# A change to a kernel

A Trainium2 kernel in raw Bass. Each change is traced through the code before it is run; then its result is given, and at the end why.

## The inputs

From the reference program:

~~~python
D_MODEL = 1024
BATCH = 1
SEQ = 256
DEPTH = 2
N_MIXERS = 3
GRID_W = 64
Q_BLOCK = 128
EPS = 1e-6
D_FF = 2816
FFN_RES = 0.5
DIFF_HEAD_DIM = 64
DIFF_HEADS = D_MODEL // (2 * DIFF_HEAD_DIM)
ROPE_THETA = 500000.0
ROPE_DIMS = DIFF_HEAD_DIM // 4
NA_HEAD_DIM = 64
NA_HEADS = D_MODEL // NA_HEAD_DIM
NA_WIN_H = 8
NA_WIN_W = 16
GQA_HEAD_DIM = 64
GQA_Q_HEADS = D_MODEL // GQA_HEAD_DIM
GQA_KV_HEADS = GQA_Q_HEADS // 4
AXIAL_THETA = 10000.0
N_A = len(range(0, DEPTH, N_MIXERS))
N_B = len(range(1, DEPTH, N_MIXERS))
N_C = len(range(2, DEPTH, N_MIXERS))
DEPTH_2 = 1
HEAD_DIM = 64
N_MOBA_HEADS = 8
N_FOX_HEADS = 8
MOBA_WIDTH = N_MOBA_HEADS * HEAD_DIM
FOX_WIDTH = N_FOX_HEADS * HEAD_DIM
MOBA_BLOCK = 256
MOBA_TOPK = 3
Q_CHUNK = 128
ROPE_DIM = HEAD_DIM // 4
D_FF_2 = 11 * D_MODEL // 4
CONV_WIDTH = 3
NORM_EPS = 1e-6
N_BRANCH = 2
NEG_INF = -1e30
IN_SPLITS = (MOBA_WIDTH, MOBA_WIDTH, MOBA_WIDTH, FOX_WIDTH, FOX_WIDTH, FOX_WIDTH, N_FOX_HEADS, N_BRANCH * D_MODEL)
def setup_inputs(seed=0):
    out = dict(first_inputs(seed))
    for name, value in second_inputs(seed + 1).items():
        if name != "x":
            out[name + "_2"] = value
    return out
def setup_inputs(seed=0):
    import zlib
    import numpy as np
    out = dict(_drawn_inputs(seed))
    spreads = {}
    factors = {'attn_norm_g_2': 8.0,
     'b_forget_2': 8.0,
     'b_gate_2': 5.538,
     'moba_q_norm_g_2': 8.0,
     'moba_k_norm_g_2': 8.0,
     'fox_q_norm_g_2': 8.0,
     'fox_k_norm_g_2': 8.0,
     'ffn_norm_g_2': 6.829,
     'ffn_conv_b_2': 8.0}
    for name, (base, spread) in spreads.items():
        noise = np.random.default_rng([zlib.crc32(name.encode()), seed]).standard_normal(out[name].shape)
        drawn = base * np.exp(spread * noise) if base else spread * noise
        out[name] = __import__('jax').numpy.asarray(drawn.astype(out[name].dtype))
    for name, factor in factors.items():
        out[name] = (out[name] * factor).astype(out[name].dtype)
    return out
~~~

## The kernel

This version passes the check below. Parts that the changes do not touch are left out, as marked.

~~~python
from contextlib import ExitStack
import concourse.bass as bass
from concourse import mybir
F32 = mybir.dt.float32
F32R = mybir.dt.float32r
ALU = mybir.AluOpType
ACT = mybir.ActivationFunctionType
AX_X = mybir.AxisListType.X
P = 128
S = 256
NT = S // P
D = 1024
KT = D // P
F = 2816
FC = 256
NCH = F // FC
# ... lines 17 to 22 left out
HD = 64
GW = 64
GR = S // GW
# ... lines 26 to 28 left out
NAP = 16
# ... lines 30 to 37 left out
def build(nc, x, norm_g, ffn1_wg, ffn1_wu, ffn1_wd, ffn2_wg, ffn2_wu, ffn2_wd, diff_w_in, diff_w_out,
# ... lines 39 to 43 left out
    with ctx:
        def sb(name, shape, dt=F32):
            return ctx.enter_context(nc.sbuf_tensor(name, shape, dt))
        def sem(name):
            return ctx.enter_context(nc.semaphore(name))
# ... lines 49 to 51 left out
        h = sb("h", [P, NT, D])
        xhi = sb("xhi", [P, KT, S], F32R)
        xlo = sb("xlo", [P, KT, S], F32R)
        thi = sb("thi", [P, 2, S], F32R)
        tlo = sb("tlo", [P, 2, S], F32R)
        qkv = sb("qkv", [P, NT, 3 * D])
        qo = sb("qo", [P, 2 * KT * S])
        qT = qo[:, 0:KT * S].rearrange("p (k s) -> p k s", s=S)
        kT = sb("kT", [P, KT, S])
        osb = qo[:, KT * S:].rearrange("p (t c) -> p t c", t=NT)
        kT1 = qo[:, KT * S:].rearrange("p (k s) -> p k s", s=S)
        sqa = sb("sqa", [P, D])
        aux = sb("aux", [P, 8192])
        gpost = sb("gpost", [P, D])
        ex = sb("ex", [P, 3, 2, S])
# ... lines 67 to 70 left out
        o_sb = qkv[:, :, 0:D]
        gA = sb("gA", [P, 96])
        gB = sb("gB", [P, B_END])
        qkg = sb("qkg", [P, 4, HD])
        lamv = sb("lamv", [P, 4, HD])
        lamp = sb("lamp", [P, 2, HD])
# ... lines 77 to 80 left out
        ssy = sb("ssy", [P, NT, 2])
        ry = sb("ry", [P, NT])
        sso = sb("sso", [P, NT, 32])
        ro = sb("ro", [P, NT, 32])
        nmx = sb("nmx", [P, 2, 2])
        rs = sb("rs", [P, NT, 16])
        ri = sb("ri", [P, NT, 16])
        wf = sb("wf", [P, KT, 8])
        wfx = sb("wfx", [P, KT, 16], F32R)
        bfg = sb("bfg", [P, 8])
        lf = sb("lf", [P, 3, NT, 8])
        lf4 = aux[:, 6144:6144 + NT * P].rearrange("p (t c) -> p t c", t=NT)
        cB = aux[:, 6144 + S:6144 + 2 * S]
        cH = thi[:, 0]
        cL = thi[:, 1]
        cR = [(xhi, xlo)[hd // 4][:, UP + hd % 4] for hd in range(8)]
        wgt = sb("wgt", [P, 2])
        cw = sb("cw", [P, 4, 2])
        ident = cst[:, C_ID:C_ID + P]
        rope = cst[:, C_ROPE:C_ROPE + 64].rearrange("p (t c) -> p t c", t=NT)
        caus = cst[:, C_CAUS:C_CAUS + P]
        tri = cst[:, C_TRI:C_TRI + 2 * S].rearrange("p (t c) -> p t c", t=NT)
# ... lines 103 to 108 stand in the diff
        cv2 = qkv[:, 1, 1024:1536].rearrange("p (f c) -> p f c", f=2)
        nab = aux[:, 0:4096].rearrange("p (a w k) -> p a w k", a=8, w=4)
# ... lines 111 to 116 stand in the diff
        bgate = aux[:, 4096:6144]
        head_row = cst[:, C_HEAD:C_HEAD + 8]
        sq4 = [sqa[:]] + [qT[:, 4 * i:4 * i + 4, :].rearrange("p k c -> p (k c)") for i in range(2)] + [sqa[:]]
        thiB, tloB = xhi[:, KT - 2:KT], xlo[:, KT - 2:KT]
        junk = ex[:].rearrange("p a b c -> p (a b c)")[:, 0:D]
        pad = qT[0:64, 0:2, :].rearrange("p k c -> p (k c)")[:, 0:508].rearrange("p (j x) -> p j x", j=4)
        padx = qT[0:64, 2:4, :].rearrange("p k c -> p (k c)")[:, 0:508]
        ps = ctx.enter_context(nc.psum_tensor("ps", [P, 8, 512], F32))
        Y, Z = 0, 4
        scratch = nc.dram_tensor("rpb_scratch", (64, 508), F32, kind="Internal").ap()
        s_dma = [sem(f"unit_landed{i}") for i in range(RING)]
        s_hi = sem("hi_done")
        s_lo = sem("lo_done")
        s_used = sem("unit_used")
        s_cst = sem("ident_landed")
        s_cst2 = sem("consts_landed")
        s_rowsB = sem("rowsB_landed")
        s_yt = sem("y_bank_done")
        s_x = [sem(f"x_landed{i}") for i in range(3)]
        s_rows = sem("first_rows_landed")
        s_rowsA = sem("other_rows_landed")
        s_nh = sem("half_exponent_set")
# ... lines 139 to 148 left out
        s_hc = sem("hidden_ready")
        s_ht = sem("hidden_transposed")
        s_hth = sem("hidden_hi")
# ... lines 152 to 155 left out
        s_qv = sem("chunk_evac_dve")
        s_qr = sem("qkv_ready")
        s_qt = sem("qk_transposed")
        s_qta = sem("qT_ready")
        s_ktv = sem("kT_ready")
        s_kta = sem("kT1_ready")
        s_kz = sem("kT_rest_zero")
        s_sc = sem("scores_done")
        s_mx = sem("max_done")
        s_ex = sem("exp_done")
        s_a = sem("probs_ready")
        s_at = sem("probs_transposed")
        s_ate = sem("probsT_ready")
        s_pv = sem("pv_done")
        s_sq = sem("head_squares")
        s_ss = sem("head_sums")
        s_ro = sem("head_rstd")
        s_v = sem("dve_step")
        s_p = sem("pool_step")
        s_pad = sem("pad_set")
        s_rp = sem("rpb_landed")
        s_scr = sem("scratch_written")
# ... lines 178 to 184 stand in the diff
        s_lsum = sem("lambda_sums")
        s_lexp = sem("lambda_exp")
        s_b2 = sem("block2_small_landed")
        s_aux2 = sem("block2_aux_landed")
        s_wf = sem("forget_weights_landed")
        s_wfh = sem("forget_hi")
        s_wfl = sem("forget_lo")
        s_fz = sem("forget_logits")
        s_fe = sem("forget_act")
        s_fv = sem("forget_dve")
        s_fc = sem("forget_cumsum")
        s_fh = sem("forget_cumsum_hi")
        s_fr = sem("forget_terms_ready")
        s_one = sem("forget_ones_set")
        s_fcv = sem("forget_rows_ready")
        s_sub = sem("sublayer_gain_ready")
        s_g = sem("gate_logits")
        s_sg = sem("gates_ready")
        s_cw = sem("conv_taps")
        s_ug = sem("up_copied")
        s_ut = sem("up_transposed")
        s_c0 = sem("conv_tap2")
# ... lines 207 to 223 left out
        def hi(act, n0, it=0):
            if isinstance(it, int) and n0 + RING * it >= N_UNITS:
# ... lines 226 to 229 left out
            nc.scalar.copy(whi[:, s], raw[:, s]).then_inc(s_hi, 1)
        def lo(dve, n0, it=0):
            if isinstance(it, int) and n0 + RING * it >= N_UNITS:
# ... lines 233 to 236 left out
        def mm3(outs, ahi, alo, s, i, start, stop):
            last = None
            for t in range(NT):
                c = slice(t * P, (t + 1) * P)
# ... lines 241 to 244 left out
        def rounded_first(pe, r, ins, s):
            pe.wait_ge(s_xh, XB[r] + 1)
            for i, (k, outs, start) in enumerate(ins):
                for t in range(NT):
                    c = slice(t * P, (t + 1) * P)
# ... lines 250 to 256 left out
        def rounded_part(pe, n0, r, j, t):
            s, c, o = slot(n0 + j), slice(t * P, (t + 1) * P), ps[:, Y + t]
# ... lines 259 to 265 left out
        def rest_part(pe, n0, r, j, t):
            s, c, o = slot(n0 + j), slice(t * P, (t + 1) * P), ps[:, Y + t]
# ... lines 268 to 271 left out
        def turned(t, k):
            return ps[:, Z + k // 2, (k % 2) * S + t * P:(k % 2) * S + (t + 1) * P]
# ... lines 274 to 297 left out
        def first_of_all(pe, n0, mid):
            def rounded(j, t, part):
                s, c, o = slot(n0 + j), slice(t * P, (t + 1) * P), ps[:, Y + t]
# ... lines 301 to 334 left out
        def held_rows(pe, units, base, r):
            for t in range(NT):
                c = slice(t * P, (t + 1) * P)
# ... lines 338 to 367 left out
        def last_rows(pe, n0, acts, base, ready=None):
            for u in range(2):
                pe.wait_ge(s_lo, RING + n0 + u + 1)
            for idx, u in ((0, 0), (1, 0), (0, 1), (1, 1), (2, 0), (2, 1), (3, 0), (3, 1)):
                t, i = idx // 2, idx % 2
                c = slice(t * P, (t + 1) * P)
# ... lines 374 to 384 left out
        def y_bank(eng, yt, last, idx):
            if idx < 3:
                eng.wait_ge(s_yt, 3 * (yt - 1) + idx + 1)
            else:
                eng.wait_ge(s_used, used(last))
# ... lines 390 to 407 left out
        def split_dve(dve, r, gain, t, b):
            for k in range(4):
                if k % 2 == 0:
                    dve.wait_ge(s_xh, XB[r] + 4 * t + 2 * b + k // 2 + 1)
                c = slice(t * P, (t + 1) * P)
# ... lines 413 to 433 left out
        def gainB(c0):
            return lambda k: gB[:, c0 + k:c0 + k + 1]
# ... lines 436 to 439 left out
        class Steps:
            def __init__(self, eng, s):
                self.eng, self.s, self.n = eng, s, 0
            def done(self, ins):
                ins.then_inc(self.s, 1)
                self.n += 1
                self.eng.wait_ge(self.s, self.n)
# ... lines 447 to 451 left out
        def pre_pool(pool, steps, r):
            pool.wait_ge(s_ssx, 2 * r + 2)
            rstd(steps, rx[:], ssx[:], D).then_inc(s_rx, 1)
# ... lines 455 to 462 left out
        def post_act(act, q, yt, last, factor, r, gain, nq):
            for idx in range(4):
# ... lines 465 to 471 left out
                nc.scalar.activation(sqa[:, i * 512:(i + 1) * 512], ps[:, Y + idx], ACT.Square,
                                     scale=D ** -0.5 / factor, accum_out=ssy[:, t, i:i + 1]).then_inc(s_ssy, 1)
            next_act(act, r, gain, nq, last)
        def zero_pool(pool, m, r):
            pool.wait_ge(s_rx, r + 1)
            nc.gpsimd.memset(kT[HD:P], 0.0).then_inc(s_kz, 1)
            pool.wait_ge(s_kz, 2 * m + 1)
            nc.gpsimd.memset(kT1[0:HD], 0.0).then_inc(s_kz, 1)
            pool.wait_ge(s_kz, 2 * m + 2)
# ... lines 481 to 492 left out
        def post_dve(dve, steps, q, last, r, gain):
            dve.wait_ge(s_gp, 16 * (q + 1))
            for t in range(NT):
                cols = [slice(0, 512), slice(512, 1024)]
# ... lines 497 to 507 left out
        def chunks(eng, n0, body):
            with eng.Fori(0, NCH - 2) as it:
                body(it)
            body(NCH - 2)
# ... lines 512 to 520 left out
        def ffn_sp(sp, n0, wg, wu, wd, gain=None, after=None):
# ... lines 522 to 525 left out
            with sp.Fori(0, NCH - 1) as it:
# ... lines 527 to 532 left out
            for j in range(2):
                down_unit(sp, n0 + 64 + j, 0, wd, (NCH - 1) * FC + j * P)
        def gate_up(pe, n0, it, units=range(UP)):
            for j in units:
                col_unit(pe, n0 + j, it, j, [Z, Z + 1])
        def ffn_pe_with(pe, f, n0, r, turn, early=False, nr=None, mid=None):
            b = 2 * NCH * f
# ... lines 540 to 546 left out
            def body(it, start):
                pe.wait_ge(s_htl, b + 2 * it + 2)
                row_unit(pe, n0 + 8, it, thi[:, 0], tlo[:, 0], Y, start, False)
                turn(it + 1)
                row_unit(pe, n0 + 9, it, thi[:, 1], tlo[:, 1], Y, False, False)
            body(0, True)
            if not early:
                with pe.Fori(1, NCH - 2) as it:
                    gate_up(pe, n0 + 4, it)
                    body(it, False)
                gate_up(pe, n0 + 4, NCH - 2)
                pe.wait_ge(s_htl, b + 2 * NCH - 2)
                row_unit(pe, n0 + 8, NCH - 2, thi[:, 0], tlo[:, 0], Y, False, False)
                turn(NCH - 1)
                held_rows(pe, [(n0 + 63, thi[:, 1], tlo[:, 1], None)] +
                          [(n0 + 64 + j, thiB[:, j], tloB[:, j], (s_htl, b + 2 * NCH - 1 + j)) for j in range(2)], Y, nr)
                return
            with pe.Fori(1, NCH - 1) as it:
                gate_up(pe, n0 + 4, it)
                body(it, False)
            if early:
                keep_warm(pe, 6, ps[:, Z, 0:P])
            pe.wait_ge(s_htl, b + 2 * NCH - 1)
            last_rows(pe, n0 + 64, [(thi[:, j], tlo[:, j]) for j in range(2)], Y, (s_htl, b + 2 * NCH))
        def rows_used(eng, n0, c, j):
# ... lines 572 to 584 stand in the diff
                        ins = nc.tensor.transpose(ps[:, Z + 2 + j, t * P:(t + 1) * P],
                                                  hs[:, t, j * P:(j + 1) * P], ident)
                ins.then_inc(s_ht, 1)
            ffn_pe_with(pe, f, n0, r, hidden_t, nr=nr, mid=mid)
        def ffn_act(act, f, n0, r):
            b = NCH * f
            LAST = NCH - 1
            def swish(last, base=Z):
                act.wait_ge(s_used, used(last))
                for t in range(NT):
                    nc.scalar.activation(silu[:, t], ps[:, base + t, 0:FC], ACT.Silu, scale=rx[:, t:t + 1]).then_inc(s_si, 1)
            def hidden(c, j):
                if j == 0:
                    act.wait_ge(s_ht, b + c + 1)
                if isinstance(c, int) and c == LAST:
# ... lines 600 to 606 stand in the diff
            for j in range(1, UP):
                hi(act, n0 + RING + j)
            hidden(0, 0)
            hidden(0, 1)
            def body(it):
                for j in range(3):
                    hi(act, n0 + RING + 4 + j, it)
                swish(n0 + 7 + RING * it)
                hi(act, n0 + RING + 7, it)
                if not isinstance(it, int):
                    for j in range(2):
                        hi(act, n0 + RING + 8 + j, it)
                    for j in range(2):
                        hidden(it + 1, j)
                    return
                hidden(it + 1, 0)
                hi(act, n0 + RING + 8, it)
                hidden(it + 1, 1)
            chunks(act, n0, body)
        def ffn_dve(dve, f, n0):
            b = NCH * f
            def gated(c, base=Z):
                for t in range(NT):
                    dve.wait_ge(s_si, 2 * b + 2 * c + t + 1)
                    nc.vector.scalar_tensor_tensor(out=hs[:, t], in0=ps[:, base + t, FC:2 * FC], scalar=rx[:, t:t + 1],
                                                   in1=silu[:, t], op0=ALU.mult, op1=ALU.mult).then_inc(s_hc, 1)
            def hidden(c, j):
                dve.wait_ge(s_hth, 2 * b + 2 * c + j + 1)
                if isinstance(c, int) and c == NCH - 1:
# ... lines 636 to 642 stand in the diff
                    for q in range(4):
                        ins = nc.vector.transpose(
                            hT[32 * q:32 * q + 32].rearrange("p j (t c) -> p j t c", t=NT)[:, :, :, 32 * i:32 * i + 32],
                            hs[32 * i:32 * i + 32].rearrange("p t (j c) -> p j t c", j=2)[:, :, :, 32 * q:32 * q + 32])
                if rows[-1] == 3:
# ... lines 648 to 653 stand in the diff
            hidden(0, 1)
            def body(it):
                for j in range(3):
                    lo(dve, n0 + RING + 4 + j, it)
                gated(it + 1)
                lo(dve, n0 + RING + 7, it)
                if not isinstance(it, int):
                    dve.wait_ge(s_hc, 2 * b + 2 * (it + 1) + 2)
                    turn_blocks(it + 1, range(2))
                    lo(dve, n0 + RING + 8, it)
                    turn_blocks(it + 1, range(2, 4))
                    lo(dve, n0 + RING + 9, it)
                    for j in range(2):
                        hidden(it + 1, j)
                    return
                hidden(it + 1, 0)
                lo(dve, n0 + RING + 8, it)
                hidden(it + 1, 1)
            chunks(dve, n0, body)
        def chunk_sp(sp, n0, w, cols):
            for c, c0 in enumerate(cols):
                for j in range(UP):
                    load(sp, n0 + UP * c + j, 0, lambda dst: [
                        (dst[:, i], w[(2 * j + i) * P:(2 * j + i + 1) * P, c0:c0 + 512]) for i in range(2)])
# ... lines 678 to 704 left out
        def evac_act(act, m, n0, e, r, order):
# ... lines 706 to 708 left out
            nc.scalar.activation(qkv[:, 0, order[e] * 512:(order[e] + 1) * 512], ps[:, chunk_bank(e, 0, m)], ACT.Copy,
                                 scale=rx[:, 0:1]).then_inc(s_qa, 1)
        def evac_dve(dve, m, n0, e, r, order):
# ... lines 712 to 714 left out
            nc.vector.tensor_scalar(qkv[:, 1, order[e] * 512:(order[e] + 1) * 512], ps[:, chunk_bank(e, 1, m)],
# ... lines 716 to 725 left out
        def part_quarter(pe, n0, r, u, at):
# ... lines 727 to 729 left out
            k, c, o = 2 * j + i, slice(t * P, (t + 1) * P), ps[:, Y + 2 * t]
# ... lines 731 to 745 left out
        def qk_cols(kind, p):
# ... lines 747 to 749 left out
            return p * P, D + p * P, 2 * D + p * P
        def keys(kind, t):
            return t + 1 if kind == "b2" else NT
        def qk_turn(pe, m, kind, which):
            for bk in range(4):
                if which == 1 and kind != "na":
                    pe.wait_ge(s_qta, 2 * m + bk + 1)
                for p in (2 * bk, 2 * bk + 1):
                    c0 = qk_cols(kind, p)[which]
                    for t in range(NT):
                        o = ps[:, Y + bk, (p % 2) * S + t * P:(p % 2) * S + (t + 1) * P]
                        ins = nc.tensor.transpose(o, qkv[:, t, c0:c0 + P], ident)
                ins.then_inc(s_qt, 1)
        def qT_act(act, m):
            for bk in range(4):
                act.wait_ge(s_qt, 6 * m + bk + 1)
                nc.scalar.activation(qT[:, 2 * bk:2 * bk + 2, :].rearrange("p k c -> p (k c)"), ps[:, Y + bk],
                                     ACT.Copy, scale=HD ** -0.5).then_inc(s_qta, 1)
        def kT_act(act, m):
            for bk in range(4):
                act.wait_ge(s_qt, 6 * m + 4 + bk + 1)
                nc.scalar.copy(kT1[HD:P, 2 * bk:2 * bk + 2, :].rearrange("p k c -> p (k c)"),
                               ps[HD:P, Y + bk]).then_inc(s_kta, 1)
        def kT_dve(dve, m):
            for bk in range(4):
                dve.wait_ge(s_qt, 6 * m + 4 + bk + 1)
                nc.vector.tensor_copy(kT[0:HD, 2 * bk:2 * bk + 2, :].rearrange("p k c -> p (k c)"),
                                      ps[0:HD, Y + bk]).then_inc(s_ktv, 1)
        def pv_bank(half, t):
            return Z + 2 + t if half else Y + 2 * t
        def attn_pe(pe, m, kind, between):
            b = NTASK * m
            pe.wait_ge(s_kz, 2 * (m + 1))
# ... lines 783 to 787 left out
            def scores(i):
# ... lines 789 to 795 left out
                for c in range(2):
                    o = ps[:, Z + i % 2, c * S:c * S + w]
# ... lines 798 to 819 left out
            def pv(i):
# ... lines 821 to 828 left out
                n, w = (1, P) if kind == "diff" else (2, HD)
                for c in range(n):
                    for st in range(keys(kind, t)):
                        ins = nc.tensor.matmul(ps[:, pv_bank(p // 4, t), (p % 4) * P + c * w:(p % 4) * P + (c + 1) * w],
                                               aT[:, i % 2, 2 * c + st], qkv[:, st, v0 + c * w:v0 + (c + 1) * w],
# ... lines 834 to 843 left out
        def attn_act(act, m, kind, between):
# ... lines 845 to 855 left out
            for i in range(NTASK + 2):
                between(i)
                if i >= 2:
# ... lines 859 to 866 left out
                    nc.scalar.copy(dst[:, 0:n, 0:k], src[:, 0:n, 0:k]).then_inc(s_ate, 1)
# ... lines 868 to 882 left out
        def attn_dve(dve, steps, m, kind, between):
            b = NTASK * m
            def head_sums(g):
                t, c = g % 2, slice(4 * (g // 2), 4 * (g // 2) + 4)
                inv2 = slice(8 + c.start, 12 + c.start)
# ... lines 888 to 896 left out
            def normal(g):
                half, t = g // 2, g % 2
                c = slice(8 * half, 8 * half + 8)
# ... lines 900 to 909 left out
            for i in range(NTASK + 1):
                between(i)
                if i in (6, 7) and kind == "b2":
                    heads = slice(4 * (i - 6), 4 * (i - 5))
                    dve.wait_ge(s_fcv, 1)
                    dve.wait_ge(s_used, used(n["gates"] + 15))
                    nc.vector.tensor_tensor((xhi, xlo)[i - 6][:, UP:KT], cB.unsqueeze(1).broadcast_to([P, 4, S]),
                                            head_row[:, heads].unsqueeze(2).broadcast_to([P, 4, S]), ALU.mult).then_inc(s_fr, 1)
# ... lines 918 to 927 left out
                    nc.vector.tensor_reduce(nmx[:, i % 2], sc, AX_X, ALU.max, negate=True).then_inc(s_mx, 1)
                if i >= 1 and kind == "diff":
                    j = i - 1
                    p, t = TASKS[j]
                    dve.wait_ge(s_ex, 2 * (b + j + 1))
                    steps.done(nc.vector.reciprocal(wgt[:, 0:1], rs[:, t, 2 * p + 1:2 * p + 2]))
                    steps.done(nc.vector.tensor_scalar(wgt[:, 1:2], rs[:, t, 2 * p:2 * p + 1], wgt[:, 0:1], lam[:, 4:5],
                                                       ALU.mult, ALU.mult))
                    nc.vector.scalar_tensor_tensor(out=ex[:, j % NEX, 0], in0=ex[:, j % NEX, 1], scalar=wgt[:, 1:2],
                                                   in1=ex[:, j % NEX, 0], op0=ALU.mult, op1=ALU.add).then_inc(s_a, 1)
                if kind == "diff" and i in (11, 12):
                    head_sums(i - 11)
                if kind == "diff" and i in (13, 14):
                    head_norm(i - 13)
                if kind != "diff" and i in (11, 12):
                    normal(i - 11)
            between(NTASK + 1)
            if kind == "diff":
                head_sums(2)
                head_sums(3)
                head_norm(2)
                head_norm(3)
# ... lines 950 to 965 stand in the diff
        def na_k_act(act):
            for bk in range(4):
                act.wait_ge(s_qt, 8 + bk + 1)
                nc.scalar.activation(*by_column(slice(HD, P), bk), ACT.Copy, scale=HD ** -0.5).then_inc(s_kta, 1)
        def na_k_dve(dve):
            for bk in range(4):
# ... lines 972 to 977 stand in the diff
            for w in (2 * tile, 2 * tile + 1):
                for r in range(GR):
                    p0 = (r % 2) * GW + NW[w] // 4
                    eng.dma_start(vwin[r::GR, w, c], qkv[p0:p0 + 32, r // 2, 2 * D + c.start:2 * D + c.stop]).then_inc(s_vw[2 * half + tile], 16)
        def na_pe(pe, between):
            b = NTASK
            pe.wait_ge(s_kz, 4)
            pe.wait_ge(s_qa, 6 + 5)
            pe.wait_ge(s_qv, 6 + 5)
            def scores(i):
                p, t = TASKS[i]
                if i >= 2:
                    pe.wait_ge(s_mx, b + i - 1)
                if i % 4 == 0:
                    pe.wait_ge(s_ktv, 4 + p // 2 + 1)
                    pe.wait_ge(s_kta, 4 + p // 2 + 1)
                for q in range(2):
                    k0 = NW[2 * t + q]
                    ins = nc.tensor.matmul(ps[:, Z + i % 2, q * P:(q + 1) * P], qB[:, p, 2 * t + q], kT[:, p, k0:k0 + P],
                                           start=True, stop=True)
                ins.then_inc(s_sc, 1)
            def turn(i):
# ... lines 1000 to 1028 left out
        def head_rows(hh, p):
            rows = slice(hh * HD, (hh + 1) * HD)
            return rows, ps[rows, Z + 2 + p % 2].rearrange("p (b h g c) -> p b h g c", b=4, h=2, g=GR)[:, :, hh]
        def token_rows(x, rows, p):
            return x[rows, p, :].rearrange("p (g b c) -> p b g c", g=GR, b=4)
        def na_out_act(act, n0, p):
# ... lines 1035 to 1037 left out
            for hh in range(2):
                rows, o = head_rows(hh, p)
                ins = nc.scalar.copy(token_rows(xhi, rows, p), o)
            ins.then_inc(s_xh, 1)
        def na_out_dve(dve, p):
            dve.wait_ge(s_xh, XB[6] + p + 1)
            for hh in range(2):
                rows, o = head_rows(hh, p)
                ins = nc.vector.tensor_tensor(token_rows(xlo, rows, p), o, token_rows(xhi, rows, p).bitcast(F32), ALU.subtract)
            ins.then_inc(s_xl, 1)
        def na_act(act, n0, between):
            b = NTASK
            for i in range(NTASK + 3):
                between(i)
                if i >= 3:
# ... lines 1053 to 1056 left out
                    nc.scalar.copy(aTw[:, j % 2], ps[:, Y + 1 + 2 * (j % 2), 0:2 * P].rearrange("p (q k) -> p q k", q=2)).then_inc(s_ate, 1)
# ... lines 1058 to 1093 left out
        def rope_dve(dve, steps, c0, groups):
            tmp = [qT[:, 0:4, :].rearrange("p k c -> p (k c)")[:, 0:groups * 16].rearrange("p (g c) -> p g c", c=16),
                   qT[:, 4:8, :].rearrange("p k c -> p (k c)")[:, 0:groups * 16].rearrange("p (g c) -> p g c", c=16)]
            for t in range(NT):
                v = qkv[:, t, c0:c0 + groups * HD].rearrange("p (g c) -> p g c", c=HD)
# ... lines 1099 to 1108 left out
        def add_dve(dve, yt, last, mid=None):
            for idx in range(4):
                if idx == 2 and mid is not None:
                    mid()
                c = slice((idx % 2) * 512, (idx % 2 + 1) * 512)
                y_bank(dve, yt, last, idx)
                nc.vector.tensor_tensor(h[:, idx // 2, c], h[:, idx // 2, c], ps[:, Y + idx], ALU.add).then_inc(s_src, 1)
        def conv_ffn_pe(pe):
            n0 = n["f4"]
            def turn(c):
                pe.wait_ge(s_ug, 2 * c + 2)
                for g in range(2):
                    for j in range(2):
                        for t in range(NT):
                            ins = nc.tensor.transpose(ps[:, Z + 2 + g, j * S + t * P:j * S + (t + 1) * P],
# ... lines 1124 to 1126 left out
        def conv_ffn_act(act):
# ... lines 1128 to 1132 left out
            def conv(c):
                act.wait_ge(s_ut, c + 1)
                act.wait_ge(s_cw, c + 1)
                for j in range(2):
                    nc.scalar.activation(cv0[:, j], ps[:, Z + 3, j * S:(j + 1) * S], ACT.Identity,
# ... lines 1138 to 1141 left out
            def hidden(c, j):
                act.wait_ge(s_cc, 2 * c + j + 1)
                rows_used(act, n0, c, j)
                nc.scalar.copy(thi[:, j], cv2[:, j]).then_inc(s_hth, 1)
# ... lines 1146 to 1163 left out
        def conv_ffn_dve(dve, steps):
            b, n0 = NCH * 4, n["f4"]
            taps = gB[:, B_CONV:B_END].rearrange("p (k f) -> p k f", k=TAPS + 1)
            def conv(c):
# ... lines 1168 to 1170 left out
                for j in range(2):
                    nc.vector.scalar_tensor_tensor(out=cv0[:, j, 1:S], in0=ps[:, Z + 3, j * S:(j + 1) * S - 1],
                                                   scalar=cw[:, 1, j:j + 1], in1=cv0[:, j, 1:S],
                                                   op0=ALU.mult, op1=ALU.add).then_inc(s_t1, 1)
                for j in range(2):
                    dve.wait_ge(s_t1, 2 * c + 1 + j)
                    nc.vector.scalar_tensor_tensor(out=cv0[:, j, 2:S], in0=ps[:, Z + 3, j * S:(j + 1) * S - 2],
                                                   scalar=cw[:, 0, j:j + 1], in1=cv0[:, j, 2:S],
                                                   op0=ALU.mult, op1=ALU.add).then_inc(s_c1, 1)
                for j in range(2):
                    dve.wait_ge(s_si2, 2 * c + j + 1)
                    nc.vector.tensor_tensor(cv2[:, j], cv1[:, j], ps[:, Z + 2, j * S:(j + 1) * S], ALU.mult).then_inc(s_cc, 1)
            def hidden(c, j):
                dve.wait_ge(s_hth, 2 * b + 2 * c + j + 1)
                nc.vector.tensor_tensor(tlo[:, j], cv2[:, j], thi[:, j].bitcast(F32), ALU.subtract).then_inc(s_htl, 1)
# ... lines 1186 to 1200 left out
        at = 0
# ... lines 1202 to 1211 left out
        def post_gain(sp, q):
# ... lines 1213 to 1215 left out
            sp.dma_start(gpost[:], norm_g[i, j:j + 1, :].broadcast_to([P, D])).then_inc(s_gp, 16)
        @block.sync
        def _(sp):
            sp.dma_start(cst[:, 0:P], const_pack[:, 0:P]).then_inc(s_cst, 16)
            sp.dma_start(h[:, 0, 0:512], x[0, 0:P, 0:512]).then_inc(s_x[0], 16)
            def load_x(j):
                if j == 0:
                    sp.dma_start(h[:, 0, 512:D], x[0, 0:P, 512:D]).then_inc(s_x[1], 16)
                if j == 1:
                    sp.dma_start(h[:, 1], x[0, P:S, :]).then_inc(s_x[2], 16)
# ... lines 1226 to 1242 left out
            for idx in range(4):
                t, c = idx // 2, slice((idx % 2) * 512, (idx % 2 + 1) * 512)
# ... lines 1245 to 1248 left out
        def _(pool):
# ... lines 1250 to 1265 left out
            nc.gpsimd.tensor_copy(padx.rearrange("p (x j) -> p j x", j=4), pad).then_inc(s_ilv, 1)
            pool.wait_ge(s_ilv, 1)
            pool.dma_start(scratch, padx).then_inc(s_scr, 16)
            pool.dma_start(win, const_pack[:, C_WIN:C_ALL].rearrange("p (w k) -> p w k", w=4)).then_inc(s_win, 16)
            pool.wait_ge(s_scr, 16)
            for i in range(64):
                w, cc = i // 16, i % 16
                if i % 8 == 0:
                    pool.wait_ge(s_ht, i // 8 + 1)
                src = bass.AP(scratch.tensor, 4 * (NW[w] // 4 - 16 * w - cc + GW - 1), [[508, 8], [8 * 508, 8], [1, P]])
                pool.dma_start(nab[cc::16, :, w], src).then_inc(s_nab, 16)
            pool.dma_start(lamv[:].rearrange("p a c -> p (a c)"), diff_lambda.rearrange("a b c -> a (b c)").broadcast_to([P, 4 * HD])).then_inc(s_lam, 16)
            for i, g in enumerate((moba_q_norm_g_2, moba_k_norm_g_2, fox_q_norm_g_2, fox_k_norm_g_2)):
                pool.dma_start(qkg[:, i], g.broadcast_to([P, HD])).then_inc(s_b2, 16)
            pool.dma_start(bfg[:], b_forget_2.broadcast_to([P, 8])).then_inc(s_b2, 16)
            pool.dma_start(wf[:], w_in_2[0, :, 3072:3080].rearrange("(k p) c -> p k c", p=P)).then_inc(s_wf, 16)
            post_pool(pool, steps, 0, 0.5)
            pre_pool(pool, steps, 1)
            zero_pool(pool, 0, 1)
            for g in range(4):
                pool.wait_ge(s_ss, g + 1)
                c = slice(4 * (g // 2), 4 * (g // 2) + 4)
# ... lines 1288 to 1293 stand in the diff
                pool.wait_ge(s_used, used(n["f1"] + 3 * i))
                v = nab[:, i // 2, 2 * (i % 2):2 * (i % 2) + 2]
# ... lines 1296 to 1310 stand in the diff
            zero_pool(pool, 2, 6)
            nc.gpsimd.memset(lf4, 0.0).then_inc(s_one, 1)
            pool.wait_ge(s_one, 1)
            nc.gpsimd.memset(cL[HD:P].bitcast(F32), 1.0).then_inc(s_one, 1)
            pool.wait_ge(s_one, 2)
            nc.gpsimd.memset(cB[0:HD], 1.0).then_inc(s_one, 1)
            pool.wait_ge(s_one, 3)
            for t in range(NT):
                pool.wait_ge(s_ss, 4 + 2 * (t + 1))
                rstd(steps, ro[:, t], sso[:, t], HD).then_inc(s_ro, 1)
            pre_pool(pool, steps, 7)
        @block.scalar
        def _(act):
            rows = norm_g.rearrange("i j (k c) -> (i j k) c", c=P)
            act.dma_start(rowsA[0:KT], rows[0:KT]).then_inc(s_rows, 16)
            act.dma_start(rowsA[KT:], rows[KT:]).then_inc(s_rowsA, 16)
            act.wait_ge(s_gT, 1)
            nc.scalar.copy(gA[:, 0:KT], ps[:, Y + 2, 0:KT]).then_inc(s_gev, 1)
            act.wait_ge(s_gev, 1)
            hi(act, 0)
            split_act(act, 0, gainA(0, 0), 0, 0)
            split_act(act, 0, gainA(0, 0), 0, 1)
# ... lines 1333 to 1338 left out
            nc.scalar.copy(gA[:, KT:], ps[:, Y + 2, KT:96])
            nc.scalar.copy(gB[:], ps[:, Y + 2, P:P + B_END]).then_inc(s_gev, 1)
# ... lines 1341 to 1404 left out
            nc.scalar.copy(wfx[:, :, 0:8], wf[:]).then_inc(s_wfh, 1)
# ... lines 1406 to 1410 left out
            for k in range(4):
                if k == 3:
                    act.wait_ge(s_ss, 5)
                nc.scalar.activation(sq4[k], qkv[:, k // 2, (k % 2) * 1536:(k % 2) * 1536 + D],
# ... lines 1415 to 1425 left out
            nc.scalar.copy(cH, ps[:, Y, 0:S]).then_inc(s_fh, 1)
# ... lines 1427 to 1440 left out
            def sigmoid(g):
                nc.scalar.activation(gates[:, :, g * D:(g + 1) * D], gates[:, :, g * D:(g + 1) * D],
# ... lines 1443 to 1462 left out
            conv_ffn_act(act)
        @block.vector
        def _(dve):
            steps = Steps(dve, s_v)
            dve.sem_inc(s_lo, RING)
            dve.wait_ge(s_gev, 1)
            lo(dve, 0)
            split_dve(dve, 0, gainA(0, 0), 0, 0)
            lo(dve, 1)
            split_dve(dve, 0, gainA(0, 0), 0, 1)
            split_dve(dve, 0, gainA(0, 0), 1, 0)
            lo(dve, 2)
            split_dve(dve, 0, gainA(0, 0), 1, 1)
            lo(dve, 3)
            for i in range(4, RING):
                lo(dve, i)
            dve.wait_ge(s_gev, 2)
            dve.wait_ge(s_rx, 1)
            ffn_dve(dve, 0, n["f0"])
            post_dve(dve, steps, 0, n["f0"] + 65, 1, gainA(0, 2))
            def na_qkv_dve(n0, r):
# ... lines 1484 to 1491 stand in the diff
                tops_dve(dve, n0 + UP * 4, range(2, UP))
                evac_dve(dve, 1, n0, 4, r, IN_ORDER)
                lo(dve, n0 + UP * 5 + RING)
                def between(i):
                    if i == 8:
                        evac_dve(dve, 1, n0, 5, r, IN_ORDER)
                    if i in (3, 5, 8):
                        lo(dve, n0 + UP * 5 + RING + (3, 5, 8).index(i) + 1)
                    if i in (15, 17):
                        lo(dve, n["out1"] + RING + i // 17)
                return between
            def qkv_dve(m, n0, r, rotate):
                for e in range(4):
                    tops_dve(dve, n0 + UP * e)
                    evac_dve(dve, m, n0, e, r, IN_ORDER)
                if rotate:
                    dve.wait_ge(s_qa, 6 * m + 4)
                    dve.wait_ge(s_qv, 6 * m + 4)
                    dve.wait_ge(s_scr, 16)
                    rope_dve(dve, steps, 0, 32)
                tops_dve(dve, n0 + UP * 4)
# ... lines 1513 to 1547 left out
            dve.wait_ge(s_nar, NAP)
# ... lines 1549 to 1561 left out
            def head_scale(t):
                dve.wait_ge(s_ro, 4 + t + 1)
                for half in range(2):
                    v = qkv[:, t, half * 1536:half * 1536 + D].rearrange("p (g c) -> p g c", c=HD)
                    steps.done(nc.vector.tensor_tensor(
                        v, v, ro[:, t, half * 16:(half + 1) * 16].unsqueeze(2).broadcast_to([P, 16, HD]), ALU.mult))
                    for w in range(2):
                        vv = v[:, 8 * w:8 * w + 8]
                        steps.done(nc.vector.tensor_tensor(
                            vv, vv, qkg[:, 2 * half + w].unsqueeze(1).broadcast_to([P, 8, HD]), ALU.mult))
# ... lines 1572 to 1578 left out
            for k in range(4):
                dve.wait_ge(s_sq, 4 + k + 1)
                nc.vector.tensor_reduce(sso[:, k // 2, (k % 2) * 16:(k % 2 + 1) * 16],
                                        sq4[k].rearrange("p (g c) -> p g c", c=HD), AX_X, ALU.add).then_inc(s_ss, 1)
# ... lines 1583 to 1610 left out
            steps.done(nc.vector.tensor_tensor(cL[32:64], ps[32:64, Y, 0:S], cH[32:64].bitcast(F32), ALU.subtract))
            steps.done(nc.vector.tensor_scalar(cB[64:96], cH[64:96].bitcast(F32), -1.0, None, ALU.mult))
            nc.vector.tensor_tensor(cB[96:128], cH[96:128].bitcast(F32), ps[96:128, Y, 0:S], ALU.subtract).then_inc(s_fcv, 1)
# ... lines 1614 to 1628 left out
            def merged(half):
                for t in range(NT):
                    idx, c = 2 * half + t, slice(half * 512, (half + 1) * 512)
# ... lines 1632 to 1634 left out
                    steps.done(nc.vector.tensor_tensor(sqa[:, t * 512:(t + 1) * 512], gates[:, t, D + c.start:D + c.stop],
# ... lines 1636 to 1643 left out
            for t in range(NT):
                steps.done(nc.vector.tensor_tensor(osb[:, t], gates[:, t, 0:D], bank(Y + 2 * t), ALU.mult))
# ... lines 1646 to 1665 left out
        def _(pe):
# ... lines 1667 to 1687 left out
                pe.wait_ge(s_qv, 6 * m + 4)
                qk_turn(pe, m, kind, 0)
                chunk_pe(pe, m, n0, 5, range(1))
                qk_turn(pe, m, kind, 1)
                no = n0 + 24
                def between(i):
                    if i == 1:
                        chunk_pe(pe, m, n0, 5, range(1, 2))
                    if i in (3, 5, 7, 9):
                        last_chunk_half(pe, n0 + UP * 5 + (i + 1) // 4 + 1, (i + 1) // 4 + 1, (i - 3) // 2 % 2, Z + 2, Z + 3)
                    if i == 15:
                        turn_out(pe, 2, o_sb, 0, Y, 2)
                    if i == 18:
                        part_unit(pe, no, 2, 0, 0, (Y, Y + 2))
                return between
            def na_qkv_pe(n0, r):
                first_chunk(pe, n0, r)
                for e in (1, 2):
                    chunk_pe(pe, 1, n0, e, range(UP))
                chunk_pe(pe, 1, n0, 3, range(UP))
                chunk_pe(pe, 1, n0, 4, range(2))
                pe.wait_ge(s_qa, 6 + 4)
# ... lines 1710 to 1716 stand in the diff
                def between(i):
                    if i in (0, 1, 2, 3, 5, 6):
                        at = i + 2 - i // 5
                        last_chunk_half(pe, n0 + UP * 5 + at // 2, at // 2, at % 2, Y, Y + 2)
                    if i == 10:
                        pe.wait_ge(s_qa, 12)
                        pe.wait_ge(s_qv, 12)
                    if 10 <= i < 18:
                        part_quarter(pe, n0 + 24, 6, (i - 10) // 4, (i - 10) % 4)
                return between
            def last_chunk_half(pe, n0, j, i, b0, b1):
                s = slot(n0)
                pe.wait_ge(s_lo, RING + n0 + 1)
                last = mm3([ps[:, b0], ps[:, b1]], xhi[:, 2 * j + i], xlo[:, 2 * j + i], s, i, False, j == UP - 1 and i == 1)
                if i == 1:
                    last.then_inc(s_used, 1)
            attn_pe(pe, 0, "diff", qkv_pe(0, n["qkv0"], 1, "diff"))
            part_unit(pe, n["out0"], 2, 1, 0, (Y, Y + 2))
            part_unit(pe, n["out0"], 2, 2, 0, (Y + 1, Y + 3))
            turn_out(pe, 2, o_sb, 1, Z, 1)
            part_unit(pe, n["out0"], 2, 3, 0, (Y + 1, Y + 3))
            end_rows(pe, n["out0"], 2, 3)
# ... lines 1739 to 1754 left out
            def forget_logits(t):
                c = slice(t * P, (t + 1) * P)
# ... lines 1757 to 1771 left out
            for t in range(NT):
                ins = nc.tensor.matmul(ps[:, Y, 0:S], lf4[:, t], tri[:, t], start=t == 0, stop=t == NT - 1)
# ... lines 1774 to 1807 left out
def constants():
# ... lines 1809 to 1813 left out
    ang = np.arange(S, dtype=np.float32)[:, None] * inv[None, :].astype(np.float32)
# ... lines 1815 to 1825 left out
    s = np.arange(S)
    for t in range(NT):
        c[:, C_TRI + S * t:C_TRI + S * (t + 1)] = (q[:, None] + t * P <= s[None])
# ... lines 1829 to 1835 left out
_OUTS = [((1, S, D), 'float32')]
# ... lines 1837 to 1855 left out
~~~

## The check

Each version is built for the chip and then run in the instruction-level simulator with its race detector on. The run must end, and the outputs must be finite and agree with the reference within bounds. A version can fail by a data race, a semaphore race, a deadlock, NaN or inf, wrong values, a read of memory that it has not written, or a refusal by the build. The simulator fills memory that was never written with NaN and refuses most reads of bytes that still belong to an earlier tile.

## Change 1, to the kernel above

~~~diff
--- before.py
+++ after.py
@@ -103,6 +103,7 @@
         silu = qkv[:, 0, 0:512].rearrange("p (t c) -> p t c", t=NT)
         hs = qkv[:, 0, 512:1024].rearrange("p (t c) -> p t c", t=NT)
         hT = qkv[:, 1, 0:512].rearrange("p (j s) -> p j s", j=2)
+        hB = qkv[:, 1, 512:1024].rearrange("p (t c) -> p t c", t=NT)
         ug = qkv[:, 0, 1024:2048].rearrange("p (t c) -> p t c", t=NT)
         cv0 = qkv[:, 1, 0:512].rearrange("p (f c) -> p f c", f=2)
         cv1 = qkv[:, 1, 512:1024].rearrange("p (f c) -> p f c", f=2)
@@ -111,6 +112,7 @@
         win = aux[:, 4096:4608].rearrange("p (w k) -> p w k", w=4)
         vwin = aux[:, 4096:8192].rearrange("p (w c) -> p w c", w=4)
         qB = qo[:].rearrange("p (a w k) -> p a w k", a=8, w=4)
+        qblk = aux[:, 4096:6144].rearrange("p (t c) -> p t c", t=NT)
         exw = ex[:].rearrange("p b c (q k) -> p (b c) q k", q=2)
         aTw = aT[:].rearrange("p b (d q) k -> p b d q k", d=2)[:, :, 0]
         gates = aux[:, 0:4096].rearrange("p (t c) -> p t c", t=NT)
@@ -178,7 +180,9 @@
         s_win = sem("window_mask_landed")
         s_ilv = sem("rpb_interleaved")
         s_vw = [sem(f"window_values_landed{i}") for i in range(4)]
-        s_qtd = sem("queries_turned")
+        s_qtd = sem("queries_moved")
+        s_qb = sem("query_blocks_transposed")
+        s_hb = sem("first_blocks_transposed")
         s_nab = sem("bias_landed")
         s_nar = sem("bias_ready")
         s_lam = sem("lambda_landed")
@@ -572,13 +576,22 @@
             if isinstance(c, int) and c == 0:
                 return
             eng.wait_ge(s_used, used(n0 + 8 + j) - RING + RING * c)
-        def by_tensor(c):
-            return isinstance(c, int) and c in (0, NCH - 1)
+        def by_tensor(c, f):
+            return isinstance(c, int) and (c == NCH - 1 or (c == 0 and f == 0))
+        def first_blocks_pool(pool, f):
+            pool.wait_ge(s_hb, f)
+            for i in range(4):
+                for q in range(4):
+                    ins = nc.gpsimd.tensor_copy(
+                        hT[32 * q:32 * q + 32].rearrange("p j (t c) -> p j t c", t=NT)[:, :, :, 32 * i:32 * i + 32],
+                        hB[32 * i:32 * i + 32].rearrange("p t (j c) -> p j t c", j=2)[:, :, :, 32 * q:32 * q + 32])
+            ins.then_inc(s_ht, 1)
+            pool.wait_ge(s_ht, NCH * f + 1)
         def ffn_pe(pe, f, n0, r, nr, mid=None):
             b = NCH * f
             def hidden_t(c):
                 pe.wait_ge(s_hc, 2 * b + 2 * c + 2)
-                if not by_tensor(c):
+                if not by_tensor(c, f):
                     return
                 for j in range(2):
                     for t in range(NT):
@@ -600,7 +613,7 @@
                     nc.scalar.copy(thiB[:, j], ps[:, Z + 2 + j, 0:S]).then_inc(s_hth, 1)
                     return
                 rows_used(act, n0, c, j)
-                nc.scalar.copy(thi[:, j], ps[:, Z + 2 + j, 0:S] if by_tensor(c) else hT[:, j]).then_inc(s_hth, 1)
+                nc.scalar.copy(thi[:, j], ps[:, Z + 2 + j, 0:S] if by_tensor(c, f) else hT[:, j]).then_inc(s_hth, 1)
             hi(act, n0 + RING)
             act.wait_ge(s_rx, r + 1)
             swish(n0 + 3, Y)
@@ -636,7 +649,7 @@
                     nc.vector.tensor_tensor(tloB[:, j], ps[:, Z + 2 + j, 0:S], thiB[:, j].bitcast(F32),
                                             ALU.subtract).then_inc(s_htl, 1)
                     return
-                nc.vector.tensor_tensor(tlo[:, j], ps[:, Z + 2 + j, 0:S] if by_tensor(c) else hT[:, j],
+                nc.vector.tensor_tensor(tlo[:, j], ps[:, Z + 2 + j, 0:S] if by_tensor(c, f) else hT[:, j],
                                         thi[:, j].bitcast(F32), ALU.subtract).then_inc(s_htl, 1)
             def turn_blocks(c, rows):
                 for i in rows:
@@ -648,6 +661,9 @@
                     ins.then_inc(s_ht, 1)
             lo(dve, n0 + RING)
             gated(0, Y)
+            if f >= 1:
+                dve.wait_ge(s_hc, 2 * b + 2)
+                nc.vector.transpose(hB[:], hs[:]).then_inc(s_hb, 1)
             for j in range(1, UP):
                 lo(dve, n0 + RING + j)
             hidden(0, 0)
@@ -950,16 +966,25 @@
             else:
                 normal(2)
                 normal(3)
-        def q_blocks(dve, t, i):
-            if t == 0 and i == 0:
+        def q_turn_dve(dve, j):
+            t, c = j // 2, slice((j % 2) * 512, (j % 2 + 1) * 512)
+            if j == 0:
+                dve.wait_ge(s_nar, NAP)
                 dve.wait_ge(s_qa, 6 + 2)
                 dve.wait_ge(s_qv, 6 + 2)
-            for q in range(4):
-                rows, c0 = slice(32 * q, 32 * q + 32), (q // 2) * HD + (2 * t + i // 2) * 16
-                ins = nc.vector.transpose(
-                    qB[rows, :, 2 * (i % 2):2 * (i % 2) + 2, c0:c0 + 16],
-                    qkv[32 * i:32 * i + 32, t, 0:D].rearrange("p (a c) -> p a c", c=P)[:, :, 32 * q:32 * q + 32])
+            nc.vector.transpose(qblk[:, t, c], qkv[:, t, c]).then_inc(s_qb, 1)
+        def q_move_pool(pool):
+            pool.wait_ge(s_kz, 4)
+            for t in range(NT):
+                pool.wait_ge(s_qb, 2 * t + 2)
+                for i in range(4):
+                    for q in range(4):
+                        c0 = (q // 2) * HD + (2 * t + i // 2) * 16
+                        ins = nc.gpsimd.tensor_copy(
+                            qB[32 * q:32 * q + 32, :, 2 * (i % 2):2 * (i % 2) + 2, c0:c0 + 16],
+                            qblk[32 * i:32 * i + 32, t].rearrange("p (a b c) -> p a b c", a=8, c=16)[:, :, 2 * q:2 * q + 2])
             ins.then_inc(s_qtd, 1)
+            pool.wait_ge(s_qtd, 1)
         def by_column(rows, bk):
             return (kT[rows, 2 * bk:2 * bk + 2, :].rearrange("p a (c g) -> p a g c", g=GR),
                     ps[rows, Y + bk].rearrange("p (a g c) -> p a g c", a=2, g=GR))
@@ -972,6 +997,7 @@
                 dve.wait_ge(s_qt, 8 + bk + 1)
                 nc.vector.tensor_scalar(*by_column(slice(0, HD), bk), HD ** -0.5, None, ALU.mult).then_inc(s_ktv, 1)
         def na_values(eng, half, tile):
+            eng.wait_ge(s_qtd, 1)
             eng.wait_ge(s_qa, 6 + 5 + half)
             eng.wait_ge(s_qv, 6 + 5 + half)
             c = slice(half * 512, (half + 1) * 512)
@@ -1288,6 +1314,7 @@
                 rstd(steps, ro[:, g % 2, c], sso[:, g % 2, c], P).then_inc(s_ro, 1)
             post_pool(pool, steps, 1, 1.0)
             pre_pool(pool, steps, 2)
+            first_blocks_pool(pool, 1)
             pool.wait_ge(s_nab, 16 * 64)
             pool.wait_ge(s_win, 16)
             for i in range(NAP):
@@ -1296,15 +1323,18 @@
                 nc.gpsimd.tensor_tensor(v, v, win[:, 2 * (i % 2):2 * (i % 2) + 2], ALU.add).then_inc(s_nar, 1)
             post_pool(pool, steps, 2, 0.5)
             pre_pool(pool, steps, 3)
+            first_blocks_pool(pool, 2)
             post_pool(pool, steps, 3, 0.5)
             pre_pool(pool, steps, 4)
             pool.wait_ge(s_rx, 5)
             nc.gpsimd.memset(qB[0:HD, :, :, HD:P], 0.0).then_inc(s_kz, 1)
             nc.gpsimd.memset(qB[HD:P, :, :, 0:HD], 0.0).then_inc(s_kz, 1)
+            q_move_pool(pool)
             for half in range(2):
                 na_values(pool, half, 1)
             post_pool(pool, steps, 4, 1.0)
             pre_pool(pool, steps, 5)
+            first_blocks_pool(pool, 3)
             post_pool(pool, steps, 5, 0.5)
             pool.dma_start(bgate, b_gate_2.rearrange("a b c -> a (b c)").broadcast_to([P, 2 * D])).then_inc(s_aux2, 16)
             pre_pool(pool, steps, 6)
@@ -1484,8 +1514,8 @@
                 for e in range(4):
                     for j in range(UP):
                         tops_dve(dve, n0 + UP * e, range(j, j + 1))
-                        if e >= 2:
-                            q_blocks(dve, e - 2, j)
+                        if e == 2:
+                            q_turn_dve(dve, j)
                     evac_dve(dve, 1, n0, e, r, IN_ORDER)
                 tops_dve(dve, n0 + UP * 4, range(2))
                 na_k_dve(dve)
@@ -1710,7 +1740,7 @@
                 pe.wait_ge(s_qv, 6 + 4)
                 qk_turn(pe, 1, "na", 1)
                 chunk_pe(pe, 1, n0, 4, range(2, UP))
-                pe.wait_ge(s_qtd, 8)
+                pe.wait_ge(s_qtd, 1)
                 pe.wait_ge(s_kta, 4 + 3)
                 pe.wait_ge(s_ktv, 4 + 3)
                 chunk_pe(pe, 1, n0, 5, range(1))
~~~

### Trace

1. Diff, in order.
 - View `hB = qkv[:, 1, 512:1024]`.
 - View `qblk = aux[:, 4096:6144]`, over `win` and half of `vwin`.
 - `s_qtd` is renamed; `s_qb` and `s_hb` are added.
 - `by_tensor(c, f)`: chunk 0 goes through the tensor engine only for f = 0. `first_blocks_pool` does 16 copies from `hB` to `hT`, with one increment of `s_ht`.
 - ACT and DVE `hidden` select `hT` or PSUM by `f`.
 - DVE transposes `hs` into `hB` when f >= 1.
 - `q_blocks` becomes `q_turn_dve` (4 transposes into `qblk`) and `q_move_pool` (32 copies into `qB`).
 - `na_values` waits on `s_qtd`.
 - Pool gains three `first_blocks_pool` calls and one `q_move_pool`.
 - DVE calls `q_turn_dve` at e == 2 only.
 - PE waits `s_qtd` 1 instead of 8.

2. Values of the FFN block move. A DVE transpose works on independent 32x32 blocks, as the Trainium skill's VectorE page says. So `hB[32i+u, t, 32m+r] = hs[32i+r, t, 32m+u]`. The copy for (i, q) puts `hB[32i+u, t, 128j+32q+r]` into `hT[32q+u, j, 128t+32i+r]`. That equals `hs[32i+r, t, 128j+32q+u]`, the transposed hidden value. For i=0, q=0, hT partitions 0-31, columns 0-31 and 128-159, are right. For i=3, q=3, partitions 96-127, columns 96-127 of each t, are right. The 16 pairs cover all of `hT`.

3. Operands. Each Pool copy has 32 partitions starting at 0/32/64/96 and three free dims [2, 2, 32] on both sides, all in SBUF. The source and destination quadrants differ when i != q. The skill gives no ban on that; it describes each core's native 16 partitions for ordinary work and leaves shifted starts unstated, so a small doubt stays. The DVE transposes have one input, free sizes of 512, both multiples of 32, and fp32 data as in the old transposes.

4. FFN read-after-write. `gated(0, Y)` increments `s_hc` twice. DVE then waits `s_hc` at `2 * b + 2`: for f=1, b=11, the value is 24, which is 22 from f0 plus 2. The transpose increments `s_hb` to f. Pool waits `s_hb` >= f: 1, 2, 3 for f = 1, 2, 3, and only DVE increments it. All reads of `hB` are therefore ordered.

5. Does one increment on the last of 16 Pool copies cover the others? The skill calls GPSIMD per-Q7 strict FIFO, and an instruction completes when all eight cores are done. Each core has then finished its share of the earlier copies. The copies do not read each other's output, so the cross-core warning does not apply within the group.

6. Count of `s_ht`. f0 gives 11: PE for chunk 0, DVE for 1-9, PE for 10. In f1 Pool gives 12, and ACT `hidden(0, 0)` waits `b + c + 1` = 12. DVE's chunk 1 increment makes 13, but only after `hidden(0, 1)` on DVE, which waits `s_hth`, which follows ACT's wait for 12. No foreign increment can replace Pool's. A middle chunk, c=5, waits 17, given by DVE. The last, c=10, waits 22, given by PE, because `by_tensor(10, f)` still holds. PE's `hidden_t(0)` now returns after its wait without incrementing, so there is no double count.

7. Overwrites. `turn_blocks(1)` writes `hT` after both ACT copies of chunk 0 (`s_hth`) and after DVE's own subtracts. `gated(1)` overwrites `hs` after the DVE transpose, whose completion DVE knows through `s_hb`, Pool's `s_ht` and ACT's `s_hth`, which it waited for in `hidden(0, 0)`. Pool's first write of `hT` in f comes after `s_hb`, then `s_hc`, `s_si`, and ACT's `s_used` wait on the new gate/up units; those matmuls follow PE's transposes of `o_sb`. `hB` over `o_sb` in tile 1 is covered by the same chain. ACT's last `hT` read of the preceding FFN precedes its `swish`. `hB` is rewritten next in a later layer, after DVE has waited `s_hth`, hence after Pool's `s_ht`.

8. Could `thi` be overwritten too early, since ACT no longer waits on PE's transpose? `rows_used` returns at c == 0. ACT's wait now reaches PE through `swish`'s `s_used` for the new units, and PE starts and completes matmuls in program order, so older `thi` readers are done.

9. Pool order. `pre_pool(2)` is the norm before f1, then `s_hb` 1; `pre_pool(3)`, then `s_hb` 2; `pre_pool(5)` before f3, then 3. Each DVE transpose depends on `s_rx` of that layer, already given by the preceding `pre_pool`. The bias adds come later but still before `post_pool(2)`, and their waits on f1 units are only lower bounds. No cycle.

10. Query values. `qblk[32i+u, t, 128a+32q+16w+k] = qkv[32i+16w+k, t, 128a+32q+u]`. The view `(a b c)` with a=8, c=16 gives b=8, and `2*q:2*q+2` selects exactly 32q+16w+k, shape [32, 8, 2, 16]. The destination is window 2(i%2)+w, column `c0+k`, the old layout. For t=0, i=0, q=0, c0=0; for t=1, i=3, q=3, c0=64+48=112, ending at 128. The old transposes wrote the same elements.

11. Query waits. j=0..3 gives t=0,0,1,1, with column halves 0 and 1. DVE waits `s_qa` and `s_qv` at 8, the old values, before reading chunks 0 and 1. `s_qb` climbs to 4; Pool waits 2 before t=0 and 4 before t=1. `s_kz` is 2 from `zero_pool(0)` and 4 after the two memsets, so Pool's `s_kz` 4 is met. The memset columns and moved columns are disjoint: rows 0-63 get zeros in 64-127 and data with c0 < 64; rows 64-127 the reverse.

12. `qblk` overlaps `win`. Pool's last read of `win` carries `s_nar` 16, and DVE waits `s_nar` NAP at j == 0. That occurs in f1, long before, so it cannot block. `nab` ends at 4096 and is untouched.

13. `qblk` overlaps `vwin` windows 0 and 1. Those DMAs could overwrite blocks still being moved; `eng.wait_ge(s_qtd, 1)` in `na_values` closes it. Pool's own path has already increased `s_qtd`. For SP, `s_qtd` depends on DVE at e=2 and Pool, while SP already waits for chunk 4's evacuation, which is later. SP's call site is left out; its loads for chunk 2 precede those of chunk 4, so no new cycle appears.

14. PE waits `s_qtd` 1 before chunk 5. Pool needs nothing from chunk 5 to get there, and `na_values` on Pool comes afterwards. The scores read `qB` after this wait and after `s_kz` 4. `s_qtd` gets a single increment, so no wait for 8 may remain; the printed ones are changed.

15. Forecast. The added orders close on printed lines. The riskiest access is `qblk` over `win` and `vwin`, closed by `dve.wait_ge(s_nar, NAP)` and `eng.wait_ge(s_qtd, 1)`. The remaining doubt is quadrant-shifted Pool copies and unseen uses of `aux` or `qkv`. A pass is expected.

Verdict before the run: it passes the check (chance of passing: 82 in 100).

### Result

The version passed the check. It also gave the right result on a Trainium2 chip.

## Why change 1 passed

A near version failed with a data race:

~~~text
RaceCondition: Serialization hazard (Pool instruction with Q7 core 0 reading SBUF partitions 32-47 then Pool instruction with Q7 core 2 reading SBUF partitions 32-47): the earlier instruction is Pool instruction #123 and engine Pool is only synchronized with Pool instructions through #115 when the current instruction issues; two Q7 cores both reading, or both writing, the same 16 SBUF partitions at the same time can corrupt data and hang the Pool engine (seen on trn2 hardware). Make the Pool engine wait for the earlier instruction's completion before it issues the current one.
Earlier instruction:
[cut]
~~~

From that version to this one:

~~~diff
--- before.py
+++ after.py
@@ -587,4 +587,5 @@
                         hB[32 * i:32 * i + 32].rearrange("p t (j c) -> p j t c", j=2)[:, :, :, 32 * q:32 * q + 32])
             ins.then_inc(s_ht, 1)
+            pool.wait_ge(s_ht, NCH * f + 1)
         def ffn_pe(pe, f, n0, r, nr, mid=None):
             b = NCH * f
@@ -984,4 +985,5 @@
                             qblk[32 * i:32 * i + 32, t].rearrange("p (a b c) -> p a b c", a=8, c=16)[:, :, 2 * q:2 * q + 2])
             ins.then_inc(s_qtd, 1)
+            pool.wait_ge(s_qtd, 1)
         def by_column(rows, bk):
             return (kT[rows, 2 * bk:2 * bk + 2, :].rearrange("p a (c g) -> p a g c", g=GR),
~~~

The fragile place is the end of a new run of Pool copies, where a full-width Pool instruction follows and no other wait covers the run. Every copy takes 32 partitions, starting at 0, 32, 64 or 96. Q7 cores are counted from the operand's start, so for `i` = 1 core 0 reads partitions 32-47 of `hB` or `qblk`. Inside a run only cores 0 and 1 work, and each 16-partition group always falls to the same core. A following full-width Pool instruction gives partitions 32-47 to core 2, and Pool program order does not order two cores.

`pool.wait_ge(s_ht, NCH * f + 1)` and `pool.wait_ge(s_qtd, 1)` hold Pool until the run's last copy is complete, and with it each core's earlier shares. The near version differs only by lacking both, and its message names exactly core 0 then core 2 reading 32-47. The later instruction is likely the bias add on `v` after `first_blocks_pool(pool, 1)`; the message does not name it. The deciding rule, about two cores reading or both writing the same partitions, comes from the message; the GPSIMD page supplies the missing barrier between cores. On entry, `s_hb` follows DVE work that needed this layer's `s_rx`, and `pool.wait_ge(s_kz, 4)` covers the memsets.

The trace in hindsight. The forecast was right. The trace found the data layout and semaphore counts sound, but did not reach the real risk. Step 5 came nearest, noting that the cores run their shares in order, yet looked only inside a group of copies, never at the full-width instruction after it. Step 1 left both tail waits unlisted, and no step tested them. Step 3 is false in one detail: the free dims [2, 2, 32] hold only for the FFN block copies, while the query copies into `qB` have [8, 2, 16], as step 10 says; nothing in the verdict rests on it. The result settles step 3's doubt about copies with shifted starts, in the checker and for the result on the chip. Step 7's ordering past `o_sb` and step 13's account of SP's loads rested partly on left-out lines; the pass found no race there.

To carry over. When Pool compute instructions on part of the partitions start above partition 0, count the Q7 cores from each start, and check that a Pool wait or an explicit drain covers their completion before an instruction in which another core reads the same 16 partitions that they read, or writes the same 16 partitions that they write.
